# A change to a kernel

A Trainium2 kernel in raw Bass. Each change is traced through the code before it is run; then its result is given, and at the end why.

## The inputs

From the reference program:

~~~python
D_MODEL = 1024
BATCH = 1
SEQ = 256
DEPTH = 2
GRID_W = 64
CTX_LEN = 256
N_MOD = 9
NA_HEADS = 8
HEAD_DIM = 64
NA_WIDTH = NA_HEADS * HEAD_DIM
NA_KH = 8
NA_KW = 16
POOL_GROUPS = 4
POOL_CH = 128
POOL_WIDTH = POOL_GROUPS * POOL_CH
POOL_WINDOWS = (2, 4, 8, 16)
MIX_WIDTH = NA_WIDTH + POOL_WIDTH
IN_WIDTH = 3 * NA_WIDTH + POOL_WIDTH
D_FF = 2816
ROPE_THETA = 10000.0
ROPE_PAIRS = HEAD_DIM // 4
RMS_EPS = 1e-6
NEG_INF = -1e30
N_MIXERS = 2
N_ATTN_LAYERS = (DEPTH + 1) // 2
N_MLSTM_LAYERS = DEPTH // 2
DIL_CONFIGS = ((128, 1), (512, 4), (2048, 16))
N_GROUPS = len(DIL_CONFIGS)
ATTN_HEADS = 8
ATTN_HEAD_DIM = 128
ATTN_WIDTH = ATTN_HEADS * ATTN_HEAD_DIM
ATTN_IN_WIDTH = N_GROUPS * 3 * ATTN_WIDTH
ROT_DIM = ATTN_HEAD_DIM // 4
ROPE_THETA_2 = 500000.0
BLOCK = 128
MLSTM_HEADS = 8
MLSTM_QK_DIM = D_MODEL // 2 // MLSTM_HEADS
MLSTM_V_DIM = D_MODEL // MLSTM_HEADS
QK_WIDTH = MLSTM_HEADS * MLSTM_QK_DIM
MLSTM_CHUNK = 64
CONV_WIDTH = 4
_drawn_inputs = setup_inputs
def setup_inputs(seed=0):
    out = dict(first_inputs(seed))
    for name, value in second_inputs(seed + 1).items():
        if name != "x":
            out[name + "_2"] = value
    return out
def setup_inputs(seed=0):
    import zlib
    import numpy as np
    out = dict(_drawn_inputs(seed))
    spreads = {}
    factors = {'na_rpb': 8.0,
     'attn_norm_2': 2.963,
     'mlstm_conv_b_2': 26.423,
     'mlstm_ig_bias_2': 64.0,
     'mlstm_norm_2': 3.299,
     'mlstm_fg_bias_2': 43.776,
     'mlstm_head_gain_2': 5.546}
    for name, (base, spread) in spreads.items():
        noise = np.random.default_rng([zlib.crc32(name.encode()), seed]).standard_normal(out[name].shape)
        drawn = base * np.exp(spread * noise) if base else spread * noise
        out[name] = jnp.asarray(drawn.astype(out[name].dtype))
    for name, factor in factors.items():
        out[name] = (out[name] * factor).astype(out[name].dtype)
    return out
~~~

## The kernel

This version passes the check below. Parts that the changes do not touch are left out, as marked.

~~~python
from contextlib import ExitStack
import numpy as np
import concourse.bass as bass
from concourse import mybir
F32 = mybir.dt.float32
F32R = mybir.dt.float32r
I32 = mybir.dt.int32
ALU = mybir.AluOpType
ACT = mybir.ActivationFunctionType
AX = mybir.AxisListType.X
D = 1024
DFF = 2816
# ... lines 13 to 35 left out
class Steps:
    def __init__(self, sem, by=1):
        self.sem, self.by, self.n, self.table, self.known = sem, by, 0, {}, False
    def up(self, *names):
        self.n += self.by
        for name in names:
            assert self.table.get(name, self.n) == self.n and (self.known or name not in self.table), (name, self.n)
            self.table[name] = self.n
        return self.sem, self.by
    def at(self, name):
        return self.sem, self.table[name] if self.known else 1
# ... lines 47 to 49 left out
    def wait_ge(self, sem, value):
        if self.had.get(sem.name, 0) < value:
            self.had[sem.name] = value
            self.e.wait_ge(sem, value)
class Dry:
    def then_inc(self, sem, by):
        return self
# ... lines 57 to 61 left out
class Ring:
    def __init__(self):
        self.queue, self.of, self.before = [(b, None) for b in range(NP)], {}, {}
# ... lines 65 to 67 left out
    def full(self, fill):
        self.queue.append((self.of[fill], fill))
class Feed:
    def __init__(self, units, order):
        self.units, self.order = units, order
# ... lines 73 to 77 left out
        self.next, self.count, self.through = 0, 0, set()
        self.until = 8
        self.sums, self.picked, self.summed, self.ticks = 0, 0, [], 0
    def unit(self):
        return self.order[self.count]
    def use(self):
        self.through.add(self.order[self.count])
        self.count += 1
    def due(self):
        while self.next < len(self.units):
# ... lines 88 to 93 left out
            if kind == "side":
# ... lines 95 to 98 left out
                else:
                    self.summed.append((what[0:3], self.ticks))
# ... lines 101 to 106 left out
    def tick(self):
        self.ticks += 1
        if self.summed and self.ticks - self.summed[0][1] >= 3:
# ... lines 110 to 115 left out
    def every(self):
        while self.summed:
            yield from self.one()
# ... lines 119 to 127 stand in the diff
DW_AT = [(0, 1), (2, 3), (4, 5), (6, 7), (), (), (), (), (), (), (), ()]
ROWS_AT = [(0, 1), (2, 3), (4, 5), (), (6, 7)]
MS_AT = [(), (), (0,), (1,), (2, 3), (4,), (5,), (6,), (7,), (), (), ()]
# ... lines 131 to 139 left out
def weight_stream(a):
# ... lines 141 to 188 left out
        for u in range(2):
            stream.append(side_src(0, 0, h, u) + ("side", (0, 0, h, u)))
            stream.append(side_src(0, 1, h, u) + ("plain", None))
# ... lines 192 to 198 stand in the diff
        push_gu(gu1[l, 1], (l, 1))
        push_down(dn1[l, 1], (l, 1))
    at = {"att": len(stream)}
# ... lines 202 to 218 left out
    order = [n for n in range(len(stream)) if stream[n][3] != "side"]
    return stream, order, at
def build(nc, a, out):
    with ExitStack() as ctx:
# ... lines 223 to 226 left out
        units, order, first_of = weight_stream(a)
# ... lines 228 to 232 left out
        SHORT = (Hcut[:, 0, :, 0:256], Hcut[:, 0, :, 256:512])
# ... lines 234 to 254 left out
        T, A, V, G = [Steps(sem(n)) for n in ("matmul_done", "scalar_done", "vector_done", "pool_done")]
# ... lines 256 to 260 left out
        every = [T, A, V, G, *first_landed, *raw_landed, *LD.values()]
        def at(off, *dims):
            n = int(np.prod(dims))
            assert off + n <= AR, (off, n)
            v = arena[:, off:off + n]
            if len(dims) == 2:
                v = v.rearrange("p (a b) -> p a b", a=dims[0])
            elif len(dims) == 3:
                v = v.rearrange("p (a b c) -> p a b c", a=dims[0], b=dims[1])
            return v
# ... lines 271 to 280 left out
        HS = [hs[:, i, :] for i in range(2)]
# ... lines 282 to 376 left out
        def mods_there(w, Q, i):
# ... lines 378 to 381 left out
                w.wait_ge(*V.at(("mods", m + 1, 1)))
            if i < 2 and Q == "F00":
# ... lines 384 to 389 stand in the diff
            return qt >= 2 or (l == 1 and h % 2 == 1)
        def probs_of(l, hp, s, z):
# ... lines 392 to 396 left out
        def tensor_program(e):
            w, feed, ring = Waits(e), Feed(units, order), Ring()
            def bank(fill):
                b = bank_of[fill] = ring.take(fill)
                if ring.before[fill] is not None:
                    w.wait_ge(*freed(ring.before[fill]))
                return ps[b]
# ... lines 404 to 410 left out
            def unit(k, m, ahead=0):
                n = feed.order[feed.count + ahead]
                assert units[n][1:3] == (k, m), (n, units[n][1:3], k, m)
                w.wait_ge(*V.at(("lo", n)))
                v = lambda t: t.rearrange("p (k m) -> p k m", k=k)
                return n, (v(hi_of(n)), v(lo_of(n)))
# ... lines 417 to 420 left out
            def plain(l, v, h):
                fill = ("row", l, v, h)
                b = bank(fill)
                for u in range(2):
                    n = feed.unit()
                    assert kind_of[n] == "plain"
# ... lines 427 to 430 left out
                    if u == 1:
                        i.then_inc(*T.up(("unit", n), fill))
                        ring.full(fill)
                    else:
                        i.then_inc(*T.up(("unit", n)))
                    through()
                    yield
            def vector_turn(l, v):
                fill = ("vt", l, v)
                b = bank(fill)
# ... lines 441 to 444 left out
                ring.full(fill)
            def mod_steps(todo):
                for what, l, v, h in todo:
                    if what == "pick":
# ... lines 449 to 453 left out
                        b, a_ = bank(fill), SUMS[acc_of[l, v, h] % RING][0]
# ... lines 455 to 460 left out
                        ring.full(fill)
                        for _ in feed.due():
                            pass
            def turn(Q, t):
                for hb in range(2):
                    f = ("turn", Q, t, hb)
                    b = bank(f)
# ... lines 468 to 472 left out
                    ring.full(f)
# ... lines 474 to 476 left out
            def ready(Q, t, kt, b):
                if kt == 0 and Q != "F00":
                    warm(b, WARM.get((Q, t), 0))
                if kt % 4 == 0:
                    w.wait_ge(*V.at(("hlo", Q, t, kt // 4)))
            def begin(Q, chunk, more=None):
                todo = {"F00": ["t0", "gate 0", "t1", "up 0", "t2", 1, "t3", 2, 3]}.get(
                    Q, [0, "t2", 1, "t3", 2, 3] if PRE_TILES[Q] == 4 else [0, "t1", 1])
                for what in todo:
                    if isinstance(what, int):
                        chunk(what)
                    elif what in ("gate 0", "up 0"):
                        chunk(0, what == "up 0")
                    else:
                        turn(Q, int(what[1]))
                        if more and what == "t1" and PRE_TILES[Q] == 2:
                            more()
            def gate_up(P, N):
                nt = N // 128
                J = 1 if nt == 4 else 2
                start, got = feed.count, {}
                def part(t, u):
                    j, g = u // 2, u % 2
                    f, (xhi, xlo) = ("s", P, j, t), tokens(P)
                    if g == 0:
                        bank(f)
# ... lines 503 to 540 left out
                begin(P, chunk, more and (lambda: part(0, 2)))
# ... lines 542 to 548 left out
                for j in range(J, NF // 2):
                    fills = [(g, P, j, s) for g in "gu" for s in range(2)]
                    bs = {f: bank(f) for f in fills}
                    for g in "gu":
                        n, (hi, lo) = unit(8, 256)
                        for s in range(2):
                            f = (g, P, j, s)
                            for k in range(8):
                                L = (hi[:, k, 128 * s:128 * s + 128], lo[:, k, 128 * s:128 * s + 128])
# ... lines 558 to 561 left out
                            if s == 1:
                                i.then_inc(*T.up(f, ("unit", n)))
                            else:
                                i.then_inc(*T.up(f))
                            ring.full(f)
# ... lines 567 to 571 left out
                assert len(feed.summed) < 2
            def out_product(P, nk, left, Q):
                nt, U = TILES[P], TAIL[P]
                bs = {(t, h): bank(("y", P, t, h)) for t in range(nt) for h in range(2)}
                def products(k, t, unit_of):
                    L, (hi, lo) = left(k, t), unit_of
                    for h in range(2):
                        i = mm3(bs[t, h], (L[0][:, 128 * t:128 * t + 128], L[1][:, 128 * t:128 * t + 128]),
                                (hi[:, k % 2, 512 * h:512 * h + 512], lo[:, k % 2, 512 * h:512 * h + 512]),
                                k == 0, k == nk - 1)
                    return i
                for j in range(nk // 2 - U):
                    n, parts = unit(2, D)
                    for k in (2 * j, 2 * j + 1):
                        for t in range(nt):
                            i = products(k, t, parts)
                        i.then_inc(*T.up(("k", P, k), *[("unit", n)] if k % 2 else []))
# ... lines 589 to 592 left out
                got = {}
                for t in range(nt):
                    for u in range(U):
                        if t == 0:
                            got[u] = unit(2, D, u)
                        n, parts = got[u]
                        for k in range(nk - 2 * U + 2 * u, nk - 2 * U + 2 * u + 2):
                            i = products(k, t, parts)
                        names = ([("unit", n)] if t == nt - 1 else []) + ([("y", P, t)] if u == U - 1 else [])
                        if names:
                            i.then_inc(*T.up(*names))
                        if u == U - 1:
                            for h in range(2):
                                ring.full(("y", P, t, h))
# ... lines 607 to 617 left out
            def project_tile(Q, name, t, last):
                b, (xhi, xlo) = bank((*name, t)), tokens(Q)
                for kt in range(8):
                    if kt % 4 == 0:
                        n, (hi, lo) = unit(4, 512, kt // 4 - (feed.count - first_unit[0]))
                    ready(Q, t, kt, b)
                    i = mm3(b, (xhi[:, kt, 128 * t:128 * t + 128], xlo[:, kt, 128 * t:128 * t + 128]),
                            (hi[:, kt % 4, :], lo[:, kt % 4, :]), kt == 0, kt == 7)
                    if kt == 3 and last:
                        i.then_inc(*T.up(("unit", n)))
                        through()
                i.then_inc(*T.up((*name, t), *[("unit", n)] if last else []))
                ring.full((*name, t))
                if last:
                    through()
            first_unit = [0]
            def project(name, tts, flush):
                bs = {t: bank((*name, t)) for t in tts}
                for u in range(2):
                    n, (hi, lo) = unit(4, 512)
                    for t in tts:
                        for k in range(4):
                            kt = 4 * u + k
                            i = mm3(bs[t], (Hhi[:, kt, 128 * t:128 * t + 128], Hlo[:, kt, 128 * t:128 * t + 128]),
                                    (hi[:, k, :], lo[:, k, :]), kt == 0, kt == 7)
                        if t == tts[-1]:
                            i.then_inc(*T.up((*name, t), ("unit", n))) if u else i.then_inc(*T.up(("unit", n)))
                        elif u:
                            i.then_inc(*T.up((*name, t)))
                        if u:
                            ring.full((*name, t))
                        mod_steps(feed.tick())
                    through()
                    if u == 0:
# ... lines 652 to 658 stand in the diff
                        b = bank(("tt", l, g, t))
                        w.wait_ge(*(G.at(("z", l, g, t)) if t < 2 else A.at(("z", l, g, t))))
                        for k in range(4):
                            i = e.transpose(b[:, 128 * k:128 * k + 128], ZQ[t][:, 128 * k:128 * k + 128], ident())
# ... lines 663 to 672 stand in the diff
                items, steps = items_of(l), pairs(l)
                def scores(n):
# ... lines 675 to 681 stand in the diff
                def turns(n):
                    nb = 4 if items[n][1] < 2 else 2
                    b = bank(("pt", l, n))
# ... lines 685 to 688 left out
                    ring.full(("pt", l, n))
                def values(j):
# ... lines 691 to 694 left out
                    b = bank(f)
# ... lines 696 to 703 left out
                    ring.full(f)
                def pool_in(g):
                    b = bank(("px", l, g))
# ... lines 707 to 718 left out
                    ring.full(("px", l, g))
                def pool_out(g):
                    N = 512 if l == 0 else 256
                    b = bank(("py", l, g))
                    w.wait_ge(*A.at(("px", l, g)))
                    w.wait_ge(*LD["wp"].at(l))
# ... lines 725 to 743 stand in the diff
                        through()
                def step(j):
# ... lines 746 to 753 left out
                    for g in range(4):
                        if j == POOL_AT[l] + g:
                            pool_in(g)
                        if j == POOL_AT[l] + g + 1:
                            pool_out(g)
                p = 0
                for i in range(-1, len(steps) + 3):
                    for _ in range(U_AT[l][i + 1] if i + 1 < len(U_AT[l]) else 0):
                        u_part(p)
                        p += 1
                    if i < 0:
                        flush()
                    else:
                        step(i)
                assert not feed.summed
# ... lines 769 to 774 left out
                out_product(f"M{l}", 8, left, f"F{l}1")
            def attention():
                later = []
                def flush():
                    for name in later:
                        t = name[-1]
                        b = bank(("at", *name))
# ... lines 782 to 785 left out
                        ring.full(("at", *name))
                    later.clear()
                items = [(h, qt) for h in range(4) for qt in range(2)]
                def scores(half, n):
# ... lines 790 to 792 left out
                    for gs in ((0, 1, 2),) if qt == 0 else ((0, 1), (2,)):
                        f = ("as", half, n, gs[0])
                        b = bank(f)
# ... lines 796 to 799 left out
                        ring.full(f)
                def turns(half, n):
                    qt = items[n][1]
                    z = S3[n % 3]
                    for gs in ((0, 1, 2),) if qt == 0 else ((0, 1), (2,)):
                        f = ("ar", half, n, gs[0])
                        b = bank(f)
# ... lines 807 to 813 left out
                        ring.full(f)
                def values(half, h):
                    pt, f = P3[h], ("av", half, h)
                    b = bank(f)
# ... lines 818 to 825 left out
                    ring.full(f)
# ... lines 827 to 833 left out
                def project(half, g, t, step):
                    bs = [bank(("ap", half, g, t, i)) for i in range(2)]
                    for u in range(2):
                        n, (hi, lo) = unit(4, 512)
                        for i in range(2):
                            for k in range(4):
                                kt = 4 * u + k
                                c = mm3(bs[i], (SHORT[0][:, kt, 128 * i:128 * i + 128], SHORT[1][:, kt, 128 * i:128 * i + 128]),
                                        (hi[:, k, :], lo[:, k, :]), kt == 0, kt == 7)
                            names = [("unit", n)] if i else []
                            if u:
                                names.append(("ap", half, g, t, i))
                                ring.full(("ap", half, g, t, i))
                            if names:
                                c.then_inc(*T.up(*names))
                            if i:
                                through()
                            step(2 * u + i)
                        if u == 0:
                            flush()
                    if t < 2:
                        later.extend((half, g, t, i) for i in range(2))
                first_unit[0] = feed.count
                begin("AT", lambda i: project_tile("AT", ("ap", 0, 0, 0), i, i == 1))
# ... lines 858 to 878 left out
            def mlstm():
                def vo(j, slot, order):
                    start, got = feed.count, {}
                    bs = [bank(("vo", j, t)) for t in range(2)]
                    for i, (u, t) in enumerate(order):
# ... lines 884 to 886 left out
                        for k in range(4):
                            kt = 4 * u + k
# ... lines 889 to 957 left out
                i.then_inc(*T.up("gates", ("unit", n)))
                ring.full("gates")
                through()
                for j in range(4):
                    n, (hi, lo) = unit(8, 256)
                    for s in range(2):
# ... lines 964 to 967 left out
                        if s == 1:
                            i.then_inc(*T.up(("qk", j, s), ("unit", n)))
# ... lines 970 to 1033 left out
        def scalar_program(e):
            w, feed = Waits(e), Feed(units, order)
            def advance():
                for n in feed.due():
                    if kind_of[n] == "cut":
                        w.wait_ge(*landed(n).at(n))
                        if nth[n] >= CUT:
                            w.wait_ge(*T.at(("unit", cuts[nth[n] - CUT])))
                        e.activation(hi_of(n), slot(n), ACT.Copy).then_inc(*A.up(("hi", n)))
# ... lines 1043 to 1069 left out
            def x_squares(P, t):
                if P == "first":
                    w.wait_ge(*LD["x" if t < 2 else "c"].at("xc"))
                else:
                    for h in range(2):
                        w.wait_ge(*(G if h == 0 and P in GATED else V).at(("x", P, t, h)))
# ... lines 1076 to 1084 left out
            def scaled(P, t):
                if P != "G1":
                    o = stat(P, t) + 11
                    w.wait_ge(*V.at(("xr", P, t)))
                    if P == "first":
                        w.wait_ge(*V.at(("took", 0)))
                        w.wait_ge(*T.at(("unit", 1)))
# ... lines 1092 to 1137 left out
            def part(P, N, k):
                if k >= NF:
                    return
                hi = HS[0] if k == 0 and N == 512 else acts(N, k)[0]
# ... lines 1142 to 1149 left out
                e.activation(hi, at(ACT_AT, NF, N)[:, k, :], ACT.Copy).then_inc(*A.up(("phi", P, k)))
# ... lines 1151 to 1204 left out
            def project(evac, tts, flush, ticks):
                for u in range(2):
                    for t in tts:
                        if ticks:
                            mod_steps(feed.tick())
                        elif u == 0 and t < 3:
                            evac(t)
                    through()
                    if u == 0:
                        flush()
                for t in tts if ticks else tts[3:]:
# ... lines 1216 to 1222 stand in the diff
                        f = ("tt", l, g, t)
                        w.wait_ge(*T.at(f))
                        e.activation((QT, KT)[g][:, :, 128 * t:128 * t + 128], bk(f).rearrange("p (k t) -> p k t", k=4),
                                     ACT.Copy, scale=0.125 if g == 0 else 1.0).then_inc(*A.up(f, ("free", f)))
                    later.clear()
                def evac(g, t):
# ... lines 1229 to 1244 stand in the diff
                def scores(n):
                    N = 512 if items[n][1] < 2 else 256
# ... lines 1247 to 1278 left out
                def values(j):
                    hp, qt = steps[j]
                    if qt % 2:
# ... lines 1282 to 1288 left out
                        else:
                            w.wait_ge(*T.at(("pj", l, 3, 2 * s + 1)))
# ... lines 1291 to 1301 left out
                def pool_out(g):
                    f, N, o = ("py", l, g), 512 if l == 0 else 256, VEC["pool_scale"] + 4 * l + g
                    w.wait_ge(*T.at(f))
                    w.wait_ge(*T.at(("pj", l, 3, tts[3][-1])))
# ... lines 1306 to 1313 stand in the diff
                        turns(2 * j - 4)
                        turns(2 * j - 3)
# ... lines 1316 to 1322 left out
                    if l == 0 and j == EARLY:
                        w.wait_ge(*T.at(("pj", l, 3, 3)))
                        w.wait_ge(*A.at(("pv", l)))
                        e.activation(Hhi[:, 0, 256:512], QT[:, 0, 256:512], ACT.Copy).then_inc(*A.up(("vhi", l, 0, 1)))
                    for g in range(4):
                        if j == POOL_AT[l] + g:
                            pool_in(g)
                        if j == POOL_AT[l] + g + 1:
                            pool_out(g)
                p = 0
                for i in range(-1, len(steps) + 3):
                    done = range(p, p + (U_AT[l][i + 1] if i + 1 < len(U_AT[l]) else 0))
# ... lines 1335 to 1347 stand in the diff
                    for name in later:
                        g, t = name[1:3]
# ... lines 1350 to 1356 left out
                    later.clear()
                def evac(half, g, t, i):
                    f = ("ap", half, g, t, i)
                    w.wait_ge(*T.at(f))
                    if t < 2:
                        for s, name in z3_free[i]:
                            w.wait_ge(*s.at(name))
                        z3_free[i] = [(T, ("at", half, g, t, i))]
                        e.activation(XN[i][:, 0:512], bk(f), ACT.Copy).then_inc(*A.up(f, ("free", f)))
                    else:
                        if half:
                            w.wait_ge(*T.at(("av", 0, 3)))
                        e.activation(V3[g][:, i, :], bk(f), ACT.Copy).then_inc(*A.up(("v3", half, g, i), ("free", f)))
# ... lines 1370 to 1400 left out
                def project(half, g, t, step):
                    for u in range(2):
                        for i in range(2):
                            if i:
                                through()
                            if u:
                                evac(half, g, t, i)
                            step(2 * u + i)
                        if u == 0:
                            flush()
                    if t < 2:
                        later.extend((half, g, t, i) for i in range(2))
                w.wait_ge(*T.at(("y", "F11", 1)))
                for half in range(2):
                    for p, (g, t) in enumerate(AT_ORDER[half]):
                        if half and p < 3:
                            project(half, g, t, lambda i: step(0, 4 * p + i))
                        elif half and p >= 6:
                            project(half, g, t, lambda i: step(1, 4 * (p - 6) + i - 2))
                        else:
                            project(half, g, t, lambda i: None)
                    if half == 0:
                        flush()
# ... lines 1424 to 1429 left out
            def mlstm():
                def vo(j, slot, order):
                    for i, (u, t) in enumerate(order):
# ... lines 1433 to 1462 left out
                def evac(j, s):
                    f, c_ = ("qk", j, s), 2 * j + s
                    o3, ob = VEC["conv_w"] + 24 + c_, VEC["conv_b"] + c_
                    w.wait_ge(*T.at(f))
                    if j:
                        w.wait_ge(*V.at(("cv", j - 1, s)))
                        w.wait_ge(*A.at(("qk", j - 1, s)))
                    e.activation(XP[s][:, 3:259], bk(f)[:, 0:256], ACT.Copy).then_inc(*A.up(("xp", j, s)))
                    e.activation(CV[s], bk(f)[:, 0:256], ACT.Identity, scale=vec[:, o3:o3 + 1],
                                 bias=vec[:, ob:ob + 1]).then_inc(*A.up(("cv3", j, s), ("free", f)))
# ... lines 1473 to 1583 left out
        def vector_program(e):
# ... lines 1585 to 1589 left out
            def advance():
                for n in feed.due():
                    if kind_of[n] == "cut":
                        w.wait_ge(*A.at(("hi", n)))
# ... lines 1594 to 1633 left out
            def vector_columns(l, v, f, k0, k1):
# ... lines 1635 to 1654 left out
                if v in GATE:
# ... lines 1656 to 1658 left out
                    done, half = ("gcol", l, v, k1 // 8), 0.5 if GATE[v][1] else 1.0
                    e.scalar_tensor_tensor(out=gcol[:, k0:k1, 0:ns], in0=mt, scalar=half, in1=gT,
                                           op0=ALU.mult, op1=ALU.mult).then_inc(*V.up(done))
                else:
                    done = ("mods", m, k1 // 8)
                    e.scalar_tensor_tensor(out=mods[:, m, k0:k1, 0:ns], in0=mt, scalar=1.0, in1=gT,
                                           op0=ALU.add, op1=ALU.mult).then_inc(*V.up(done))
# ... lines 1666 to 1677 left out
            def y_added(P, t):
# ... lines 1679 to 1689 left out
                for h in range(2):
                    q, f = XN[h][:, 512 * (t % 2):512 * (t % 2) + 512], ("y", P, t, h)
                    if t >= 2:
                        w.wait_ge(*(G if h == 0 else V).at(("x", P, t - 2, h)))
# ... lines 1694 to 1697 left out
            def scales(P, t):
# ... lines 1699 to 1701 left out
                if P != "G1":
                    w.wait_ge(*V.at(("xr", P, t)))
                    if P == "first":
                        w.wait_ge(*V.at(("took", 0)))
                        w.wait_ge(*T.at(("unit", 1)))
# ... lines 1707 to 1726 left out
            def lows(Q, i):
                xhi, xlo = tokens(Q)
                for hb in range(2):
                    hi = xhi[:, 4 * hb:4 * hb + 4, 128 * i:128 * i + 128]
# ... lines 1731 to 1734 left out
            def boundary(P, Q):
# ... lines 1736 to 1748 left out
                def lo(t):
# ... lines 1750 to 1754 left out
                if TILES[P] == 4 and TAIL[P] == 3:
                    yd(0), xd(0), yd(1), ev(0), xd(1), lo(0), yd(2), th(), xd(2), ev(1), th(), lo(1), yd(3), ev(2)
                    lo(2), xd(3), ev(3), lo(3), th()
                elif TILES[P] == 4:
                    yd(0), xd(0), yd(1), ev(0), xd(1), yd(2), lo(0), th(), yd(3), xd(2), ev(1), lo(1), xd(3), th(), ev(2)
                    lo(2), ev(3), lo(3)
                elif P in GATED:
                    yd(0), xd(0), th(), ev(0), lo(0), th(), yd(1), th(), xd(1), ev(1), lo(1)
                else:
                    yd(0), xd(0), ev(0), th(), lo(0), th(), yd(1), xd(1), ev(1), lo(1), th()
            def part(P, N, k):
                if k >= NF:
                    return
                hi, lo = acts(N, k)
                if k == 0 and N == 512:
                    hi, lo = HS
                w.wait_ge(*A.at(("phi", P, k)))
                e.tensor_tensor(lo, at(ACT_AT, NF, N)[:, k, :], hi.bitcast(F32), ALU.subtract).then_inc(
# ... lines 1773 to 1852 left out
            def project(evac, tts, ticks):
                for u in range(2):
# ... lines 1855 to 1873 stand in the diff
                                    bk(f).rearrange("p (h d) -> p h d", h=8), ct, ALU.mult)
                    pv = bk(f).rearrange("p (h f d) -> p h f d", h=16, f=2)
                    xv = x_[:, 512:1024].rearrange("p (h f d) -> p h f d", h=16, f=2)
                    for s in range(2):
                        st = rope[:, t, 1, :].rearrange("p (r f d) -> p r f d", r=2, f=2)[:, :, s, :]
                        st = st.unsqueeze(1).to_broadcast([128, 8, 2, 16])
                        i = e.tensor_tensor(xv[:, :, s, :].rearrange("p (h r) d -> p h r d", r=2),
                                            pv[:, :, 1 - s, :].rearrange("p (h r) d -> p h r d", r=2), st, ALU.mult)
                    i.then_inc(*V.up(("rot", l, g, t), ("free", f)))
                def masked(hp):
                    w.wait_ge(*LD["bb"].at(("bb", l)))
# ... lines 1885 to 1893 stand in the diff
                    h, qt = items[n]
                    N, f, o = 512 if qt < 2 else 256, ("sc", l, n), item(n)
# ... lines 1896 to 1927 left out
                def pool_out(g):
                    f, N, o = ("py", l, g), 512 if l == 0 else 256, VEC["pool_scale"] + 4 * l + g
                    w.wait_ge(*A.at(("yhi", l, g)))
                    e.scalar_tensor_tensor(out=Hlo[:, 4 + g, 0:N], in0=bk(f)[:, 0:N], scalar=vec[:, o:o + 1],
# ... lines 1932 to 1938 stand in the diff
                        if 0 <= j - 1 < len(steps):
                            divide(2 * j - 2 + z)
# ... lines 1941 to 1950 left out
                    for g in range(4):
                        if j == POOL_AT[l] + g + 1:
                            pool_out(g)
                p, late = 0, ()
                for i in range(-1, len(steps) + 3):
                    done = range(p, p + (U_AT[l][i + 1] if i + 1 < len(U_AT[l]) else 0))
                    p = done.stop
                    if i >= 0:
                        step(i)
                    for q in late:
                        u_part(q)
                    late = done
                sums_user[:] = [(V, ("zs", l, n_items - 1 if l else n_items - 3)), (T, ("px", l, 3))]
            def attention():
                def evac(half, g, t, i):
                    if t == 2:
                        return
                    f = ("ap", half, g, t, i)
                    z4 = XN[i][:, 0:512].rearrange("p (h d) -> p h d", h=4)
                    t1 = XN[i][:, 512:640].rearrange("p (h d) -> p h d", h=4)
                    t2 = XN[i][:, 640:768].rearrange("p (h d) -> p h d", h=4)
                    w.wait_ge(*A.at(f))
                    w.wait_ge(*V.at("rope2"))
                    if z3_user[i]:
                        w.wait_ge(*V.at(z3_user[i][0]))
                    z3_user[i] = [("z3", half, g, t, i)]
                    e.tensor_tensor(t1, z4[:, :, 0:32], rope2[:, i, 0, :].unsqueeze(1).to_broadcast([128, 4, 32]),
                                    ALU.mult)
                    for s in range(2):
                        sn = rope2[:, i, 1, 16 * s:16 * s + 16].unsqueeze(1).to_broadcast([128, 4, 16])
                        c = e.tensor_tensor(t2[:, :, 16 * s:16 * s + 16], z4[:, :, 16 - 16 * s:32 - 16 * s], sn,
                                            ALU.mult)
                    c.then_inc(*V.up(("z3t", half, g, t, i)))
                    w.wait_ge(*V.at(("z3t", half, g, t, i)))
                    e.tensor_tensor(z4[:, :, 0:32], t1, t2, ALU.add).then_inc(*V.up(("z3", half, g, t, i)))
# ... lines 1986 to 2026 left out
                def project(half, g, t, step):
                    for u in range(2):
                        for i in range(2):
                            if i:
                                through()
                            step(2 * u + i)
                            if u:
                                evac(half, g, t, i)
                for half in range(2):
                    for p, (g, t) in enumerate(AT_ORDER[half]):
                        if half and p < 3:
                            project(half, g, t, lambda i: step(0, 4 * p + i))
                        elif half and p >= 6:
                            project(half, g, t, lambda i: step(1, 4 * (p - 6) + i - 2))
                        else:
                            project(half, g, t, lambda i: None)
# ... lines 2043 to 2047 left out
            def mlstm():
                def vo(j, slot, order):
                    for i, (u, t) in enumerate(order):
# ... lines 2051 to 2097 left out
                    e.tensor_scalar(d[:, 0:128], cs("after"), lf(0), None, ALU.mult).then_inc(*V.up(("r0", h)))
                    e.tensor_scalar(d[:, 128:256], cs("ones"), lf(1), None, ALU.mult).then_inc(*V.up(("r1", h)))
                    e.tensor_scalar(d[:, 256:384], cs("after"), lf(1), None, ALU.mult).then_inc(*V.up(("r2", h)))
# ... lines 2101 to 2167 left out
                def head_parts(hb):
# ... lines 2169 to 2174 left out
                    for t in range(2):
                        hi = SHORT[0][:, 4 * hb:4 * hb + 4, 128 * t:128 * t + 128]
# ... lines 2177 to 2222 left out
            def rope_tables():
# ... lines 2224 to 2235 left out
                for f, (turns_, shift_) in enumerate([(0.25, float(np.float32(np.pi / 2))), (0.0, 0.0)]):
                    e.tensor_scalar(TT, ANG, float(1 / (2 * np.pi)), turns_, ALU.mult, ALU.add).then_inc(
                        *V.up(("tt", f)))
                    w.wait_ge(*V.at(("tt", f)))
# ... lines 2240 to 2293 left out
            for l in range(2):
                gate_up(f"F{l}0", 512)
                down(f"F{l}0", 512, f"M{l}")
                mixer(l)
                out_product(8, lambda k: None, TAIL[f"M{l}"])
                boundary(f"M{l}", f"F{l}1")
# ... lines 2300 to 2319 left out
        def gpsimd_program(e):
            w = Waits(e)
            def summed_over_partitions(l, v):
                for h in range(2):
                    q, ns = acc_of[l, v, h], streams(l, v)
                    w.wait_ge(*V.at(("side", l, v, h)))
                    for s in range(ns):
                        t = SUMS[q % RING][s]
                        e.partition_all_reduce(t, t, 128, bass.bass_isa.ReduceOp.add).then_inc(
                            *G.up(("total", l, v, h, s)))
                    w.wait_ge(*G.at(("total", l, v, h, ns - 1)))
# ... lines 2331 to 2351 left out
            def post(P):
                for t in range(TILES[P]):
                    xs = xt[t][:, 0:512]
                    w.wait_ge(*V.at(("upd", P, t, 0)))
# ... lines 2356 to 2373 stand in the diff
                for q in range(2):
                    for i in range(6):
                        src = bass.AP(rpbs.tensor, 3720 * l + (5 - q + i) * 31 + 15, [[7439, 64], [465, 8], [1, 64]])
                        e.dma_start(BB[64 * q:64 * q + 64, :, i, :], src).then_inc(
                            *LD["bb"].up(*[("bb", l)] if (q, i) == (1, 5) else []))
                w.wait_ge(*T.at(("turn", f"M{l}", 3, 1)))
                e.dma_start(WPOOL, a["w_pool"][l].rearrange("g c d -> c g d")).then_inc(*LD["wp"].up(l))
                if l == 0:
                    o, n = CST["pool_c"]
# ... lines 2383 to 2389 stand in the diff
            w.wait_ge(*LD["c"].at("xc"))
            w.wait_ge(*landed(FIRST + RAW - 1).at(FIRST + RAW - 1))
# ... lines 2392 to 2421 left out
        def sync_program(e):
            w = Waits(e)
            def fetch(n):
                if n >= FIRST + RAW:
                    p = n - RAW
                    if kind_of[p] == "cut":
                        w.wait_ge(*V.at(("lo", p)))
                    elif kind_of[p] == "side":
                        w.wait_ge(*V.at(("took", p)))
                    else:
                        w.wait_ge(*T.at(("unit", p)))
# ... lines 2433 to 2486 left out
def tables():
# ... lines 2488 to 2505 left out
    def window(n, w):
        q = np.arange(n)
        lo, hi = np.clip(q - w // 2, 0, n), np.clip(q - w // 2 + w, 0, n)
# ... lines 2509 to 2564 left out
~~~

## The check

Each version is built for the chip and then run in the instruction-level simulator with its race detector on. The run must end, and the outputs must be finite and agree with the reference within bounds. A version can fail by a data race, a semaphore race, a deadlock, NaN or inf, wrong values, a read of memory that it has not written, or a refusal by the build. The simulator fills memory that was never written with NaN and refuses most reads of bytes that still belong to an earlier tile.

## Change 1, to the kernel above

~~~diff
--- before.py
+++ after.py
@@ -119,9 +119,10 @@
 GATE = {2: (1, True), 5: (3, False), 8: (5, True)}
 GATES = [(l, v) for l in range(2) for v in GATE]
 PRE_GAIN = {1: 0, 4: 2, 7: 4}
-MIX_ORDER = (2, 0, 1, 3)
-U_AT = [[6, 2, 4, 4] + [2] * 8, [6, 3, 4, 3]]
-POOL_AT = [12, 5]
+MIX_ORDER = [(2, 0, 1, 3), (1, 0, 2, 3)]
+WHOLE = [3, 2]
+U_AT = [[6, 2, 4, 4] + [2] * 8, [8, 8, 8, 8, 4, 6, 6]]
+POOL_AT = [12, 6]
 EARLY = 11
 AT_ORDER = [[(g, t) for g in range(3) for t in range(3)],
             [(g, t) for g in range(3) for t in range(2)] + [(g, 2) for g in range(3)]]
@@ -192,7 +193,7 @@
     for l in range(2):
         push_gu(gu1[l, 0], (l, 0))
         push_down(dn1[l, 0], (l, 0))
-        for g in MIX_ORDER:
+        for g in MIX_ORDER[l]:
             push(("cols", a["w_in"][l], 512 * g), "cut")
         for u in units_of(("out", a["w_out"][l], 8))[2:] + units_of(("out", a["w_out"][l], 8))[:2]:
             stream.append(u + ("cut", None))
@@ -384,6 +385,9 @@
                 w.wait_ge(*V.at(("took", 4)))
         def pairs(l):
             return [(hp, qt) for hp in range(4) for qt in ((0, 2, 1, 3) if l == 0 else (0, 1))]
+        def part_tiles(l):
+            tts = [[0, 1, 2, 3] if l == 0 or g in (1, 2) else [0, 1] for g in range(4)]
+            return tts, [(g, t) for g in MIX_ORDER[l][WHOLE[l]:] for t in tts[g]]
         def items_of(l):
             return [(2 * hp + z, qt) for hp, qt in pairs(l) for z in range(2)]
         def by_scalar(l, h, qt):
@@ -652,7 +656,9 @@
                         flush()
             def mixer(l):
                 n_items = 32 if l == 0 else 16
-                tts = [[0, 1, 2, 3] if l == 0 or g in (1, 2) else [0, 1] for g in range(4)]
+                tts, tiles = part_tiles(l)
+                order = MIX_ORDER[l]
+                early_g, late_g = [g for g in order if g < 2]
                 later = []
                 def flush():
                     for g, t in later:
@@ -663,10 +669,12 @@
                         i.then_inc(*T.up(("tt", l, g, t)))
                         ring.full(("tt", l, g, t))
                     later.clear()
-                assert len(tts[MIX_ORDER[0]]) == 4
+                assert len(tts[order[0]]) == 4
                 first_unit[0] = feed.count
-                begin(f"M{l}", lambda t: project_tile(f"M{l}", ("pj", l, MIX_ORDER[0]), t, t == 3))
-                for g in MIX_ORDER[1:3]:
+                begin(f"M{l}", lambda t: project_tile(f"M{l}", ("pj", l, order[0]), t, t == 3))
+                if order[0] < 2:
+                    later.extend((order[0], t) for t in tts[order[0]])
+                for g in order[1:WHOLE[l]]:
                     project(("pj", l, g), tts[g], flush)
                     if g < 2:
                         later.extend((g, t) for t in tts[g])
@@ -675,7 +683,7 @@
                     h, qt = items[n]
                     p0, hp, k0 = 64 * (h % 2), h // 2, 0 if qt < 2 else 256
                     b = bank(("sc", l, n))
-                    w.wait_ge(*A.at(("tt", l, 1, tts[1][-1])))
+                    w.wait_ge(*A.at(("tt", l, late_g, tts[late_g][-1])))
                     e.matmul(b[:, 0:512 - k0], QT[p0:p0 + 64, hp, 128 * qt:128 * qt + 128], KT[p0:p0 + 64, hp, k0:512],
                              start=True, stop=True).then_inc(*T.up(("sc", l, n)))
                     ring.full(("sc", l, n))
@@ -725,19 +733,20 @@
                     e.matmul(b[:, 0:N], WPOOL[:, g, :], KT[:, g % 2, 0:N], start=True,
                              stop=True).then_inc(*T.up(("py", l, g)))
                     ring.full(("py", l, g))
-                start, got, banks, last = feed.count, {}, {}, tts[3][-1]
+                start, got, banks = feed.count, {}, {}
                 def u_part(p):
-                    t, kt = p // 8, p % 8
+                    (g, t), kt = tiles[p // 8], p % 8
+                    last, u = tts[g][-1], 2 * (g - tiles[0][0]) + kt // 4
                     if kt == 0:
-                        banks[t] = bank(("pj", l, 3, t))
-                    if kt // 4 not in got:
-                        got[kt // 4] = unit(4, 512, kt // 4 - (feed.count - start))
-                    n, (hi, lo) = got[kt // 4]
+                        banks[t] = bank(("pj", l, g, t))
+                    if u not in got:
+                        got[u] = unit(4, 512, u - (feed.count - start))
+                    n, (hi, lo) = got[u]
                     i = mm3(banks[t], (Hhi[:, kt, 128 * t:128 * t + 128], Hlo[:, kt, 128 * t:128 * t + 128]),
                             (hi[:, kt % 4, :], lo[:, kt % 4, :]), kt == 0, kt == 7)
                     if kt == 7:
-                        ring.full(("pj", l, 3, t))
-                        i.then_inc(*T.up(("pj", l, 3, t), *[("unit", n)] if t == last else []))
+                        ring.full(("pj", l, g, t))
+                        i.then_inc(*T.up(("pj", l, g, t), *[("unit", n)] if t == last else []))
                     elif kt == 3 and t == last:
                         i.then_inc(*T.up(("unit", n)))
                     if t == last and kt % 4 == 3:
@@ -1216,7 +1225,9 @@
                     evac(t)
             def mixer(l):
                 n_items = 32 if l == 0 else 16
-                tts = [[0, 1, 2, 3] if l == 0 or g in (1, 2) else [0, 1] for g in range(4)]
+                tts, tiles = part_tiles(l)
+                order = MIX_ORDER[l]
+                early_g, late_g = [g for g in order if g < 2]
                 later = []
                 def flush():
                     for g, t in later:
@@ -1229,16 +1240,16 @@
                     f = ("pj", l, g, t)
                     if g < 2 and t >= 2:
                         w.wait_ge(*T.at(f))
-                        if g:
-                            w.wait_ge(*T.at(("tt", l, 0, t))) if l == 0 else None
+                        if g == late_g:
+                            w.wait_ge(*T.at(("tt", l, early_g, t)))
                         e.activation(ZQ[t], bk(f), ACT.Copy).then_inc(*A.up(("z", l, g, t), ("free", f)))
                     elif g >= 2:
                         w.wait_ge(*T.at(f))
                         e.activation((VX if g == 2 else UU)[:, t, :], bk(f), ACT.Copy).then_inc(*A.up(f, ("free", f)))
                 w.wait_ge(*T.at(("y", f"F{l}0", 3)))
                 w.wait_ge(*V.at(("plo", f"F{l}0", NF - 1)))
-                for g in MIX_ORDER[:3]:
-                    project(lambda t: evac(g, t), tts[g], flush, g != MIX_ORDER[0])
+                for g in order[:WHOLE[l]]:
+                    project(lambda t: evac(g, t), tts[g], flush, g != order[0])
                     if g < 2:
                         later.extend((g, t) for t in tts[g])
                 items, steps = items_of(l), pairs(l)
@@ -1306,8 +1317,8 @@
                     e.activation(Hhi[:, 4 + g, 0:N], bk(f)[:, 0:N], ACT.Copy, scale=vec[:, o:o + 1]).then_inc(
                         *A.up(("yhi", l, g)))
                 def u_part(p):
-                    t, kt = p // 8, p % 8
-                    if t == tts[3][-1] and kt % 4 == 3:
+                    (g, t), kt = tiles[p // 8], p % 8
+                    if t == tts[g][-1] and kt % 4 == 3:
                         through()
                 def step(j):
                     if 0 <= j - 2 < len(steps):
@@ -1335,13 +1346,13 @@
                     p = done.stop
                     if i < 0:
                         flush()
-                    else:
-                        for q in done:
-                            if q % 8 == 7:
-                                evac(3, q // 8)
+                    for q in done:
+                        if q % 8 == 7:
+                            evac(*tiles[q // 8])
+                    if i >= 0:
                         step(i)
-                        for q in done:
-                            u_part(q)
+                    for q in done:
+                        u_part(q)
             def attention():
                 later = []
                 def flush():
@@ -1855,19 +1866,21 @@
                     for t in tts:
                         if ticks:
                             mod_steps(feed.tick())
-                        if u:
+                        if u if ticks else u == 0:
                             evac(t)
                     through()
             def mixer(l):
                 n_items = 32 if l == 0 else 16
-                tts = [[0, 1, 2, 3] if l == 0 or g in (1, 2) else [0, 1] for g in range(4)]
+                tts, tiles = part_tiles(l)
+                order = MIX_ORDER[l]
+                early_g, late_g = [g for g in order if g < 2]
                 def evac(g, t):
                     if g >= 2 or t >= 2:
                         return
                     f, x_ = ("pj", l, g, t), XN[t]
                     w.wait_ge(*T.at(f))
-                    if g:
-                        w.wait_ge(*G.at(("z", l, 0, t)))
+                    if g == late_g:
+                        w.wait_ge(*G.at(("z", l, early_g, t)))
                     w.wait_ge(*LD["rest"].at("rest"))
                     ct = rope[:, t, 0, :].unsqueeze(1).to_broadcast([128, 8, 64])
                     e.tensor_tensor(x_[:, 0:512].rearrange("p (h d) -> p h d", h=8),
@@ -1885,9 +1898,9 @@
                     b = BB[:, 2 * hp:2 * hp + 2].rearrange("p h i c -> p (h i) c")
                     e.tensor_tensor(b, b, cs("colmask").unsqueeze(1).to_broadcast([128, 12, 64]), ALU.add).then_inc(
                         *V.up(("bb", l, hp)))
-                for g in MIX_ORDER[:3]:
-                    project(lambda t: evac(g, t), tts[g], g != MIX_ORDER[0])
-                    if g == 1:
+                for g in order[:WHOLE[l]]:
+                    project(lambda t: evac(g, t), tts[g], g != order[0])
+                    if g == late_g:
                         masked(0)
                 items, steps = items_of(l), pairs(l)
                 def scores(n):
@@ -1932,7 +1945,8 @@
                                            in1=Hhi[:, 4 + g, 0:N].bitcast(F32), op0=ALU.mult,
                                            op1=ALU.subtract).then_inc(*V.up(("ylo", l, g), ("free", f)))
                 def u_part(p):
-                    if p // 8 == tts[3][-1] and p % 4 == 3:
+                    g, t = tiles[p // 8]
+                    if t == tts[g][-1] and p % 4 == 3:
                         through()
                 def step(j):
                     for z in range(2):
@@ -2356,18 +2370,20 @@
                     e.tensor_tensor(xs, xs, XN[0][:, 512 * (t % 2):512 * (t % 2) + 512], ALU.add).then_inc(
                         *G.up(("x", P, t, 0)))
             def mixer(l):
-                tts = [[0, 1, 2, 3] if l == 0 or g in (1, 2) else [0, 1] for g in range(4)]
+                tts, tiles = part_tiles(l)
+                order = MIX_ORDER[l]
+                early_g, late_g = [g for g in order if g < 2]
                 def evac(g):
                     for t in range(2):
                         w.wait_ge(*V.at(("rot", l, g, t)))
-                        if g:
-                            w.wait_ge(*T.at(("tt", l, 0, t)))
+                        if g == late_g:
+                            w.wait_ge(*T.at(("tt", l, early_g, t)))
                         e.tensor_tensor(ZQ[t], XN[t][:, 0:512], XN[t][:, 512:1024], ALU.add).then_inc(
                             *G.up(("z", l, g, t)))
                 w.wait_ge(*T.at(("y", f"F{l}0", 3)))
                 w.wait_ge(*V.at(("plo", f"F{l}0", NF - 1)))
                 w.wait_ge(*LD["rpb"].at("rpb"))
-                evac(0)
+                evac(early_g)
                 if l:
                     gate_store(1, 8)
                 w.wait_ge(*LD["row"].at((l, 7 + l, 1)))
@@ -2383,7 +2399,7 @@
                     w.wait_ge(*V.at("rope2"))
                     w.wait_ge(*LD["row"].at((0, 7, 1)))
                     e.dma_start(at(PC_AT, n), a["cst"][:, o:o + n]).then_inc(*LD["pc"].up("pc"))
-                evac(1)
+                evac(late_g)
             for t in range(2):
                 e.dma_start(posi[:, t:t + 1], a["positions_2"][:, 128 * t:128 * t + 128].rearrange("o p -> p o")).then_inc(
                     *LD["pos"].up(*["pos"] if t else []))
~~~

### Trace

1. The hunks in the diff's order.
 - Constants: `MIX_ORDER` is per layer, `WHOLE = [3, 2]`, `U_AT[1]` has seven entries, `POOL_AT[1]` goes 5 to 6.
 - Stream: the `w_in` column groups follow `MIX_ORDER[l]`.
 - `part_tiles` gives `tts` and the (g, t) list handled in parts.
 - Tensor: `early_g`/`late_g`, the first group may enter `later`, the scores wait uses `late_g`, and `u_part` covers two groups (banks `("pj", l, g, t)`, units `u`).
 - Scalar: `evac` waits by `late_g`; part evacuations now also happen at i = -1.
 - Vector: `evac` at u == 0 for the unticked group, the `G z` wait on `late_g`, `masked(0)` after `late_g`, new `u_part`.
 - Pool: `evac(early_g)`, then `evac(late_g)`.

2. Layer 0. The order is (2, 0, 1, 3), early 0, late 1, and `tiles` = (3,0..3). `u = 2*(3-3)+kt//4` is 0 or 1, as before. The scalar `z` wait for t = 2, 3 is `tt(0,0,t)`, as before. Vector `evac(2, t)` at u == 0 returns at once. Layer 0 keeps its instructions and waits.

3. Layer 1 counts. `tts` = [0,1], [0..3], [0..3], [0,1], so `tiles` = (2,0),(2,1),(2,2),(2,3),(3,0),(3,1), 48 parts. `U_AT[1]` sums 8+8+8+8+4+6+6 = 48. The tiles finish at i = -1, 0, 1, 2, 4 (p = 39) and 5 (p = 47). `through` fires at p = 27, 31, 43, 47, four units for two groups, on all three engines. The stream order 1, 0, 2, 3 matches the consumers.

4. Unit lookup. At p = 0, u = 0 with offset 0; at p = 4, u = 1 with offset 1. At p = 32, `u = 2*(3-2) = 2` and `feed.count - start` = 2, offset 0. At p = 36, offset 1. `banks[t]` is overwritten at (3,0) only after (2,0) was marked full. The indices close.

5. Does a unit arrive in time, given that Vector runs its parts one iteration late? Its `through` for p = 27 and 31 comes after Vector `step(3)`, which needs the scores of `step(3)`. Tensor issues those after p = 32..35, which wait for `lo` of start+2. With a lookahead of only two units this would be a cycle. `out_product` takes `got[u] = unit(2, D, u)` for u < U before any `through`, and `boundary` has a case `TAIL[P] == 3`. Three units are therefore prepared with no advance, so start+2 is ready while the count is still start. Start+3 is wanted at i = 4, after Vector's late advance in iteration 3. No cycle shows.

6. The first group is now 1, so XN is written earlier. Vector `evac(1,0)` waits `T pj(1,1,0)` and writes all 1024 columns of `XN[0]`. Could Pool still read `XN[0]` for `x(F10,3,0)`, or a transpose still read XN? `boundary` ends with `lo(3)` in Vector's own program. That low part needs the turned, scaled tile 3, whose squares wait on `G x(P,t,0)`. The inner waits of `lows` are left out, but the data it reads exists only after the turn. The early write is ordered by that chain.

7. ZQ and XN handover. Pool `z(1,1,t)` waits `V rot(1,1,t)` and follows the wait on `y F10 3`. Scalar writes `ZQ[2]`, `ZQ[3]` after `T pj`. Tensor flushes group 1 in `project` of group 0 after its first unit, waiting on G for t < 2 and A for t >= 2. Vector `evac(0,t)` waits `G z(1,1,t)` before reusing `XN[t]`. Pool's late `z(1,0,t)` waits `T tt(1,1,t)` before overwriting `ZQ[t]`. Both reuses are guarded.

8. First trip, i = -1. Tensor runs p = 0..7 for (2,0), then flushes `tt(1,0,0..1)`. Scalar flushes first (waiting on those transposes), then evacuates (2,0). Tensor does not need that evacuation for the flush: a freshly filled bank goes to the end of the ring. Scores wait `A tt(1,0,1)`; the group 1 copies into KT are earlier on Scalar, so the one count covers both QT and KT.

9. Are VX tiles read too soon? Earlier all of VX preceded the scores. Now (2,3) is evacuated by Scalar at i = 2 before `step(2)`. The loops run to `len(steps)+2`, which puts `values(j)` three iterations after its scores. Scalar's `turns(2*j-4)` at j = 2 comes after that evacuation. Values consume those turned probabilities, so a wait on their Scalar count covers VX. The wait line inside Tensor `values` is left out, but the operand requires it.

10. Is there a cycle through `w.wait_ge(*T.at(("pj", l, 3, 2 * s + 1)))`? For layer 1, s = 0 and the first odd qt is step 1, evacuated at i = 4. `pj(1,3,1)` is issued at i = 5. Tensor reaches p = 42..47 after its own `step(4)`. That step turns pair 2, and Vector `divide(2*j-2+z)` handles pair 2 in step 3. Its banks come from fills about seven back, such as `pt` and `sc` of step 3, if NP is 8; `pj(1,3,0)` is freed at the head of Scalar's iteration 4. The bank for `pj(1,3,1)` was taken at p = 40, so i = 5 begins with no new take. Scalar is released. That late wait also keeps Hhi intact until the last part has read it, group 2 included, since T's count is monotone.

11. Pool branch. UU tile 1 is copied at Scalar i = 5; `pool_in(0)` is at j = 6 and `pool_out(3)` at j = 10, the last iteration. The chunks `KT[:, g % 2]` serve hp 0 and 1, whose scores ended at step 3. This closes.

12. Modulation ticks. Layer 1 had 2*2 + 2*4 = 12 ticks in the mixer and now has 4. `tick` takes an item after three ticks, and `assert len(feed.summed) < 2` after `gate_up` leaves at most one there. One waiting item is old enough by the third tick. A remaining worry is a side unit entering during the mixer; the stream pushes only cut units in this phase, though the insides of the pushes for F11 are left out. `assert not feed.summed` would refuse the build. Pool `gate_store(1,8)` sits before the late z, and `masked(0)` needs BB, loaded behind it. Vector's four ticks precede `masked(0)`, so the columns exist provided the item was taken.

13. Bank release in the first group: `pj(1,1,0)` and `(1,1,1)` are freed by Vector `rot`, the other two by Scalar `z`. Vector's evacuations at u == 0 need both units, which were already prepared because `project_tile` takes both before a `through`. No engine waits on a later item of its own.

14. Weighing. The riskiest access is the values product on VX, closed by the order of Scalar's part evacuations before `turns(2 * j - 4)`. Next come the shortened tick count and the late unit advance, supported by the queue assertion and the three-unit tail. No printed line leads to a failure; the left-out waits keep some doubt. The forecast is a pass.

Verdict before the run: it passes the check (chance of passing: 75 in 100).

### Result

The version passed the check. It also gave the right result on a Trainium2 chip.

## Why change 1 passed

A near version deadlocked:

~~~text
DeadlockException: Deadlock detected!
simulate(): machine quiescent with 66 timeline(s) still parked — deadlock:
  core 0 I-15923: parked on SemWait { wait: SyncWait { sync_type: semaphore, id: 100, ant_name: Some("matmul_done"), wait_mode: sem_ge_imm, wait_value: Some(398), wait_reg: None }, receive_overhead_ns: 7 }
  core 0 I-18985: parked on SemWait { wait: SyncWait { sync_type: semaphore, id: 100, ant_name: Some("matmul_done"), wait_mode: sem_ge_imm, wait_value: Some(400), wait_reg: None }, receive_overhead_ns: 8 }
[cut]
~~~

From that version to this one:

~~~diff
--- before.py
+++ after.py
@@ -122,5 +122,5 @@
 MIX_ORDER = [(2, 0, 1, 3), (1, 0, 2, 3)]
 WHOLE = [3, 2]
-U_AT = [[6, 2, 4, 4] + [2] * 8, [8, 8, 8, 8, 6, 5, 5]]
+U_AT = [[6, 2, 4, 4] + [2] * 8, [8, 8, 8, 8, 4, 6, 6]]
 POOL_AT = [12, 6]
 EARLY = 11
~~~

The tight place is the stream unit first read at p = 36. There `u = 2 * (g - tiles[0][0]) + kt // 4` is 3, so Tensor waits on Vector's `lo` of start+3 (start as in `start, got, banks = feed.count, {}, {}`). Vector counts (2,3)'s two units through only in `for q in late:`, after its own `step(3)`. That step needs scores that Tensor issues after its parts of iteration 3.

`[8, 8, 8, 8, 4, 6, 6]` gives iteration 3 only p = 32 to 35, which use start+2; p = 36 falls in iteration 4, behind Tensor's `step(3)`. The near version's `[8, 8, 8, 8, 6, 5, 5]` puts p = 32 to 37 into iteration 3. Tensor then wants start+3 before it issues the scores Vector waits for, and the simulator reports a deadlock.

Both schedules sum to 48. Both finish tiles (3,0) and (3,1) at i = 4 and i = 5, take the last bank at i = 4 and call `through()` in the same iterations, so the early unit is what differs in kind. The parked waits on `matmul_done`, 398 and 400, are likely engines waiting for those Tensor results; the message names no fills. The rule fits the printed order of parts, steps and late advances: a unit must be prepared by advances that do not depend on later Tensor work. The lines that set how far ahead units are prepared, and those that place the scores inside the steps, are left out.

The trace in hindsight. The forecast was right. Step 5 decided it: it asked whether a unit arrives in time with Vector one iteration late, and closed on start+3 being wanted "at i = 4, after Vector's late advance in iteration 3". The near run breaks exactly that. 

That start+2 is ready with no advance was inferred from `TAIL[P] == 3` and `got[u] = unit(2, D, u)`, since the lookahead lines are left out. That start+3 is not ready without an advance is read from the near version's deadlock. Step 9 rested on the left-out wait in `values`, step 10 on a guess at NP, and step 12 on unprinted pushes. Step 14 called the VX read riskiest and put unit timing behind it. The pass settles the start+2 question, the drained `feed.summed` and the absence of a bank cycle in this build.

To carry over. When matmul parts are spread over pipeline iterations and another engine advances the weight feed one iteration late, compute for each iteration the highest unit the parts read, and check that its preparation does not wait on scores issued after those parts.
